# Later drain of the memory key/value stores, with the m_kv and m_nat staging buffers placed at a new SBUF address and the last memory transpose issued one product earlier

A Trainium2 kernel in raw Bass, reviewed for correctness before it was run.

## The reference

~~~python
import math
import jax
import jax.numpy as jnp
from jax import lax
import numpy as np
D_MODEL = 1024
BATCH = 1
SEQ = 1024
DEPTH = 1
DEC_BATCH = 8
DEC_SEQ = 16
PAST_LEN = 1024
CHUNK = 64
A_PAST_CHUNKS = 8
A_BAND = A_PAST_CHUNKS + 1
A_REACH = A_PAST_CHUNKS * CHUNK
N_HEADS_A = 8
HEAD_DIM_A = 64
WIDTH_A = N_HEADS_A * HEAD_DIM_A
REL_CLIP = 128
N_HEADS_B = 4
HEAD_DIM_B = 128
WIDTH_B = N_HEADS_B * HEAD_DIM_B
CONV_W = 4
B_CONV_DIM = 3 * WIDTH_B
N_HEADS_X = 4
HEAD_DIM_X = D_MODEL // N_HEADS_X
N_MEM = 256
D_FF = 2816
EPS = 1e-6
OFF_A = 0
OFF_B = OFF_A + 3 * WIDTH_A
OFF_Z = OFF_B + B_CONV_DIM
OFF_BETA = OFF_Z + WIDTH_B
OFF_DECAY = OFF_BETA + N_HEADS_B
OFF_GATE = OFF_DECAY + N_HEADS_B
N_IN = OFF_GATE + 2 * D_MODEL
kernel_name = 'hybrid_stream_band_attn_gated_delta_step'
def rmsnorm(x, g):
    xf = x.astype(jnp.float32)
    y = xf * lax.rsqrt(jnp.mean(xf * xf, axis=-1, keepdims=True) + EPS)
    return (y * g.astype(jnp.float32)).astype(x.dtype)
def l2norm(x):
    xf = x.astype(jnp.float32)
    return (xf * lax.rsqrt(jnp.sum(xf * xf, axis=-1, keepdims=True) + EPS)).astype(x.dtype)
def swiglu_ffn(x, g, w_gate, w_up, w_down):
    h = rmsnorm(x, g)
    return (jax.nn.silu(h @ w_gate) * (h @ w_up)) @ w_down
def rel_bias(table, d):
    idx = jnp.clip(d, -REL_CLIP, REL_CLIP) + REL_CLIP
    return table[:, idx].astype(jnp.float32)
def band_attention_prompt(q, k, v, table):
    bsz, s, h, dh = q.shape
    nc = s // CHUNK
    pad = ((0, 0), (A_REACH, 0), (0, 0), (0, 0))
    kp = jnp.pad(k, pad)
    vp = jnp.pad(v, pad)
    krel = jnp.arange(A_BAND * CHUNK) - A_REACH
    qrel = jnp.arange(CHUNK)
    bias = rel_bias(table, qrel[:, None] - krel[None, :])
    scale = HEAD_DIM_A ** -0.5
    def one_chunk(c):
        start = c * CHUNK
        qc = lax.dynamic_slice_in_dim(q, start, CHUNK, axis=1)
        kb = lax.dynamic_slice_in_dim(kp, start, A_BAND * CHUNK, axis=1)
        vb = lax.dynamic_slice_in_dim(vp, start, A_BAND * CHUNK, axis=1)
        sc = jnp.einsum('bqhd,bkhd->bhqk', qc, kb).astype(jnp.float32) * scale + bias
        valid = (start + krel) >= 0
        sc = jnp.where(valid[None, None, None, :], sc, -jnp.inf)
        p = jax.nn.softmax(sc, axis=-1).astype(v.dtype)
        return jnp.einsum('bhqk,bkhd->bqhd', p, vb)
    out = lax.map(one_chunk, jnp.arange(nc))
    return out.transpose(1, 0, 2, 3, 4).reshape(bsz, s, h, dh)
def band_attention_sample(q, k_new, v_new, k_cache, v_cache, table):
    t = q.shape[1]
    p_len = k_cache.shape[1]
    kk = jnp.concatenate([k_cache, k_new], axis=1)
    vv = jnp.concatenate([v_cache, v_new], axis=1)
    kpos = jnp.concatenate([jnp.arange(-p_len, 0), jnp.arange(t)])
    bias = rel_bias(table, jnp.arange(t)[:, None] - kpos[None, :])
    sc = jnp.einsum('bqhd,bkhd->bhqk', q, kk).astype(jnp.float32) * (HEAD_DIM_A ** -0.5) + bias
    p = jax.nn.softmax(sc, axis=-1).astype(vv.dtype)
    return jnp.einsum('bhqk,bkhd->bqhd', p, vv)
def causal_conv(x, prev, w):
    t = x.shape[1]
    xp = jnp.concatenate([prev, x], axis=1)
    y = xp[:, 0:t] * w[0]
    for j in range(1, CONV_W):
        y = y + xp[:, j:j + t] * w[j]
    return jax.nn.silu(y), xp[:, -(CONV_W - 1):]
def gated_delta_rule(q, k, v, g, beta, s0, blk):
    bsz, t, h, dk = q.shape
    dv = v.shape[-1]
    n = t // blk
    f32 = jnp.float32
    def blocks(a):
        return a.astype(f32).reshape(bsz, n, blk, h, -1).transpose(1, 0, 3, 2, 4)
    qc, kc, vc = blocks(q), blocks(k), blocks(v)
    gc = jnp.cumsum(blocks(g[..., None])[..., 0], axis=-1)
    bc = blocks(beta[..., None])[..., 0]
    incl = jnp.tril(jnp.ones((blk, blk), bool))
    strict = jnp.tril(jnp.ones((blk, blk), bool), -1)
    decay = jnp.exp(jnp.where(incl, gc[..., :, None] - gc[..., None, :], -jnp.inf))
    kbeta = kc * bc[..., None]
    a_mat = jnp.where(strict, jnp.einsum('nbhid,nbhjd->nbhij', kbeta, kc) * decay, 0.0) + jnp.eye(blk, dtype=f32)
    rhs = jnp.concatenate([vc * bc[..., None], kbeta * jnp.exp(gc)[..., None]], axis=-1)
    sol = lax.linalg.triangular_solve(a_mat, rhs, left_side=True, lower=True, unit_diagonal=True)
    u, w = sol[..., :dv], sol[..., dv:]
    intra = jnp.einsum('nbhid,nbhjd->nbhij', qc, kc) * decay
    qg = qc * jnp.exp(gc)[..., None]
    kdec = kc * jnp.exp(gc[..., -1:] - gc)[..., None]
    glast = jnp.exp(gc[..., -1])
    def step(s, xs):
        u_n, w_n, qg_n, intra_n, kdec_n, gl_n = xs
        v_n = u_n - jnp.einsum('bhlk,bhkv->bhlv', w_n, s)
        o = jnp.einsum('bhlk,bhkv->bhlv', qg_n, s) + jnp.einsum('bhij,bhjv->bhiv', intra_n, v_n)
        s = s * gl_n[..., None, None] + jnp.einsum('bhlk,bhlv->bhkv', kdec_n, v_n)
        return s, o
    s_fin, o = lax.scan(step, s0.astype(f32), (u, w, qg, intra, kdec, glast))
    o = o.transpose(1, 0, 3, 2, 4).reshape(bsz, t, h, dv)
    return o.astype(v.dtype), s_fin.astype(s0.dtype)
def token_mixers(h, lp, a_k_cache, a_v_cache, conv_prev, s0):
    bsz, t, _ = h.shape
    proj = h @ lp['w_in']
    def heads(cols, nh, hd):
        return cols.reshape(bsz, t, nh, hd)
    qa = heads(proj[..., OFF_A:OFF_A + WIDTH_A], N_HEADS_A, HEAD_DIM_A)
    ka = heads(proj[..., OFF_A + WIDTH_A:OFF_A + 2 * WIDTH_A], N_HEADS_A, HEAD_DIM_A)
    va = heads(proj[..., OFF_A + 2 * WIDTH_A:OFF_B], N_HEADS_A, HEAD_DIM_A)
    if a_k_cache is None:
        ya = band_attention_prompt(qa, ka, va, lp['a_rel_bias'])
        keep = min(A_REACH, t)
        new_k, new_v = ka[:, t - keep:], va[:, t - keep:]
    else:
        ya = band_attention_sample(qa, ka, va, a_k_cache, a_v_cache, lp['a_rel_bias'])
        new_k, new_v = ka, va
    xb, new_conv = causal_conv(proj[..., OFF_B:OFF_Z], conv_prev, lp['b_conv_w'])
    qb = l2norm(heads(xb[..., :WIDTH_B], N_HEADS_B, HEAD_DIM_B)) * (HEAD_DIM_B ** -0.5)
    kb = l2norm(heads(xb[..., WIDTH_B:2 * WIDTH_B], N_HEADS_B, HEAD_DIM_B))
    vb = heads(xb[..., 2 * WIDTH_B:], N_HEADS_B, HEAD_DIM_B)
    zb = heads(proj[..., OFF_Z:OFF_BETA], N_HEADS_B, HEAD_DIM_B)
    beta = jax.nn.sigmoid(proj[..., OFF_BETA:OFF_DECAY].astype(jnp.float32))
    decay_in = proj[..., OFF_DECAY:OFF_GATE].astype(jnp.float32) + lp['b_dt_bias'].astype(jnp.float32)
    g = -jnp.exp(lp['b_a_log'].astype(jnp.float32)) * jax.nn.softplus(decay_in)
    ob, new_s = gated_delta_rule(qb, kb, vb, g, beta, s0, min(CHUNK, t))
    ob = rmsnorm(ob, lp['b_out_norm']) * jax.nn.silu(zb)
    gate = jax.nn.sigmoid(proj[..., OFF_GATE:])
    merged = (gate[..., :D_MODEL] * (ya.reshape(bsz, t, WIDTH_A) @ lp['w_branch_a'])
              + gate[..., D_MODEL:] * (ob.reshape(bsz, t, WIDTH_B) @ lp['w_branch_b']))
    return merged @ lp['w_mix_out'], new_k, new_v, new_conv, new_s
def memory_kv(mem, g, wk, wv):
    m = rmsnorm(mem, g)
    bsz = mem.shape[0]
    mk = (m @ wk).reshape(bsz, N_MEM, N_HEADS_X, HEAD_DIM_X)
    mv = (m @ wv).reshape(bsz, N_MEM, N_HEADS_X, HEAD_DIM_X)
    return mk, mv
def cross_attention(x, g, wq, wo, mk, mv):
    bsz, t, _ = x.shape
    q = (rmsnorm(x, g) @ wq).reshape(bsz, t, N_HEADS_X, HEAD_DIM_X)
    sc = jnp.einsum('bqhd,bkhd->bhqk', q, mk).astype(jnp.float32) * (HEAD_DIM_X ** -0.5)
    p = jax.nn.softmax(sc, axis=-1).astype(mv.dtype)
    o = jnp.einsum('bhqk,bkhd->bqhd', p, mv).reshape(bsz, t, D_MODEL)
    return o @ wo
def trunk_layer(x, lp, mem_k, mem_v, a_k_cache, a_v_cache, conv_prev, s0):
    x = x + 0.5 * swiglu_ffn(x, lp['ffn1_norm'], lp['ffn1_w_gate'], lp['ffn1_w_up'], lp['ffn1_w_down'])
    mix, new_k, new_v, new_conv, new_s = token_mixers(rmsnorm(x, lp['mix_norm']), lp, a_k_cache, a_v_cache, conv_prev, s0)
    x = x + mix
    x = x + cross_attention(x, lp['xattn_norm'], lp['xattn_wq'], lp['xattn_wo'], mem_k, mem_v)
    x = x + 0.5 * swiglu_ffn(x, lp['ffn2_norm'], lp['ffn2_w_gate'], lp['ffn2_w_up'], lp['ffn2_w_down'])
    return x, new_k, new_v, new_conv, new_s
def setup_inputs(seed: int = 0) -> dict:
    key = jax.random.key(seed)
    keys = list(jax.random.split(key, 40))
    def nrm(shape, scale=1.0):
        return scale * jax.random.normal(keys.pop(), shape, jnp.float32)
    def gain(shape):
        return 1.0 + nrm(shape, 0.05)
    L = DEPTH
    a_len = min(A_REACH, PAST_LEN)
    dt = jnp.exp(jax.random.uniform(keys.pop(), (L, N_HEADS_B), jnp.float32, math.log(1e-3), math.log(1e-1)))
    a_init = jax.random.uniform(keys.pop(), (L, N_HEADS_B), jnp.float32, 1.0, 16.0)
    return {
        'x_prompt': nrm((BATCH, SEQ, D_MODEL)),
        'x_sample': nrm((DEC_BATCH, DEC_SEQ, D_MODEL)),
        'cache_a_k': nrm((L, DEC_BATCH, a_len, N_HEADS_A, HEAD_DIM_A)),
        'cache_a_v': nrm((L, DEC_BATCH, a_len, N_HEADS_A, HEAD_DIM_A)),
        'state_b_conv': nrm((L, DEC_BATCH, CONV_W - 1, B_CONV_DIM)),
        'state_b_s': nrm((L, DEC_BATCH, N_HEADS_B, HEAD_DIM_B, HEAD_DIM_B), 0.1),
        'cache_mem_k': nrm((L, DEC_BATCH, N_MEM, N_HEADS_X, HEAD_DIM_X)),
        'cache_mem_v': nrm((L, DEC_BATCH, N_MEM, N_HEADS_X, HEAD_DIM_X)),
        'mem_prompt': nrm((BATCH, N_MEM, D_MODEL)),
        'ffn1_norm': gain((L, D_MODEL)),
        'ffn1_w_gate': nrm((L, D_MODEL, D_FF), D_MODEL ** -0.5),
        'ffn1_w_up': nrm((L, D_MODEL, D_FF), D_MODEL ** -0.5),
        'ffn1_w_down': nrm((L, D_FF, D_MODEL), D_FF ** -0.5),
        'mix_norm': gain((L, D_MODEL)),
        'w_in': nrm((L, D_MODEL, N_IN), D_MODEL ** -0.5),
        'a_rel_bias': nrm((L, N_HEADS_A, 2 * REL_CLIP + 1), 0.5),
        'b_conv_w': nrm((L, CONV_W, B_CONV_DIM), CONV_W ** -0.5),
        'b_a_log': jnp.log(a_init),
        'b_dt_bias': dt + jnp.log(-jnp.expm1(-dt)),
        'b_out_norm': gain((L, HEAD_DIM_B)),
        'w_branch_a': nrm((L, WIDTH_A, D_MODEL), WIDTH_A ** -0.5),
        'w_branch_b': nrm((L, WIDTH_B, D_MODEL), WIDTH_B ** -0.5),
        'w_mix_out': nrm((L, D_MODEL, D_MODEL), D_MODEL ** -0.5),
        'xattn_norm': gain((L, D_MODEL)),
        'mem_norm': gain((L, D_MODEL)),
        'xattn_wq': nrm((L, D_MODEL, D_MODEL), D_MODEL ** -0.5),
        'xattn_wk': nrm((L, D_MODEL, D_MODEL), D_MODEL ** -0.5),
        'xattn_wv': nrm((L, D_MODEL, D_MODEL), D_MODEL ** -0.5),
        'xattn_wo': nrm((L, D_MODEL, D_MODEL), D_MODEL ** -0.5),
        'ffn2_norm': gain((L, D_MODEL)),
        'ffn2_w_gate': nrm((L, D_MODEL, D_FF), D_MODEL ** -0.5),
        'ffn2_w_up': nrm((L, D_MODEL, D_FF), D_MODEL ** -0.5),
        'ffn2_w_down': nrm((L, D_FF, D_MODEL), D_FF ** -0.5),
        'final_norm': gain((D_MODEL,)),
    }
def reference(x_prompt, x_sample, cache_a_k, cache_a_v, state_b_conv, state_b_s, cache_mem_k, cache_mem_v,
              mem_prompt, ffn1_norm, ffn1_w_gate, ffn1_w_up, ffn1_w_down, mix_norm, w_in, a_rel_bias,
              b_conv_w, b_a_log, b_dt_bias, b_out_norm, w_branch_a, w_branch_b, w_mix_out, xattn_norm,
              mem_norm, xattn_wq, xattn_wk, xattn_wv, xattn_wo, ffn2_norm, ffn2_w_gate, ffn2_w_up,
              ffn2_w_down, final_norm):
    xp, xs = x_prompt, x_sample
    bp = x_prompt.shape[0]
    p_a_k, p_a_v, p_b_conv, p_b_s, p_mem_k, p_mem_v = [], [], [], [], [], []
    s_a_k, s_a_v, s_b_conv, s_b_s = [], [], [], []
    for l in range(DEPTH):
        lp = {
            'ffn1_norm': ffn1_norm[l], 'ffn1_w_gate': ffn1_w_gate[l], 'ffn1_w_up': ffn1_w_up[l],
            'ffn1_w_down': ffn1_w_down[l], 'mix_norm': mix_norm[l], 'w_in': w_in[l],
            'a_rel_bias': a_rel_bias[l], 'b_conv_w': b_conv_w[l], 'b_a_log': b_a_log[l],
            'b_dt_bias': b_dt_bias[l], 'b_out_norm': b_out_norm[l], 'w_branch_a': w_branch_a[l],
            'w_branch_b': w_branch_b[l], 'w_mix_out': w_mix_out[l], 'xattn_norm': xattn_norm[l],
            'xattn_wq': xattn_wq[l], 'xattn_wo': xattn_wo[l], 'ffn2_norm': ffn2_norm[l],
            'ffn2_w_gate': ffn2_w_gate[l], 'ffn2_w_up': ffn2_w_up[l], 'ffn2_w_down': ffn2_w_down[l],
        }
        mk_p, mv_p = memory_kv(mem_prompt, mem_norm[l], xattn_wk[l], xattn_wv[l])
        conv0 = jnp.zeros((bp, CONV_W - 1, B_CONV_DIM), x_prompt.dtype)
        s_zero = jnp.zeros((bp, N_HEADS_B, HEAD_DIM_B, HEAD_DIM_B), x_prompt.dtype)
        xp, ak, av, cv, sb = trunk_layer(xp, lp, mk_p, mv_p, None, None, conv0, s_zero)
        p_a_k.append(ak)
        p_a_v.append(av)
        p_b_conv.append(cv)
        p_b_s.append(sb)
        p_mem_k.append(mk_p)
        p_mem_v.append(mv_p)
        xs, ak, av, cv, sb = trunk_layer(xs, lp, cache_mem_k[l], cache_mem_v[l], cache_a_k[l], cache_a_v[l],
                                         state_b_conv[l], state_b_s[l])
        s_a_k.append(ak)
        s_a_v.append(av)
        s_b_conv.append(cv)
        s_b_s.append(sb)
    y_prompt = rmsnorm(xp, final_norm)
    y_sample = rmsnorm(xs, final_norm)
    return (y_prompt, y_sample,
            jnp.stack(p_a_k), jnp.stack(p_a_v), jnp.stack(p_b_conv), jnp.stack(p_b_s),
            jnp.stack(p_mem_k), jnp.stack(p_mem_v),
            jnp.stack(s_a_k), jnp.stack(s_a_v), jnp.stack(s_b_conv), jnp.stack(s_b_s))
_drawn_inputs = setup_inputs
def setup_inputs(seed=0):
    import zlib
    import numpy as np
    out = dict(_drawn_inputs(seed))
    spreads = {}
    factors = {'b_out_norm': 3.638, 'xattn_norm': 8.0, 'ffn2_norm': 3.088}
    for name, (base, spread) in spreads.items():
        noise = np.random.default_rng([zlib.crc32(name.encode()), seed]).standard_normal(out[name].shape)
        drawn = base * np.exp(spread * noise) if base else spread * noise
        out[name] = jnp.asarray(drawn.astype(out[name].dtype))
    for name, factor in factors.items():
        out[name] = (out[name] * factor).astype(out[name].dtype)
    return out
~~~

## The kernel before

This version passed the check below.

Parts that the change does not touch are left out, as marked.

~~~python
from contextlib import ExitStack
import numpy as np
import concourse.bass as bass
from concourse import mybir
F32 = mybir.dt.float32
F32R = mybir.dt.float32r
ALU = mybir.AluOpType
ACT = mybir.ActivationFunctionType
AX_X = mybir.AxisListType.X
P = 128
D = 1024
KD = D // P
SEQ = 1024
DB, DS = 8, 16
T = SEQ + DB * DS
NT_TILES = T // P
THIRD = T // 3
FF = 2816
NFF = FF // P
HA, DHA, REACH, REL = 8, 64, 512, 128
HB, DHB, CW = 4, 128, 4
HX, DHX, NMEM = 4, 256, 256
WIN = REACH + P
NBIAS = WIN + P
PADP, PADS = SEQ + CW - 1, DS + CW - 1
PADDED = PADP + DB * PADS
NEG = -1e30
EPS = 1e-6
SBUF_END = 229376
RING = 3
NPS = 4
class Counter:
    def __init__(self, nc, ctx, name):
        self.sem = ctx.enter_context(nc.semaphore(name))
# ... lines 35 to 38 left out
def slot(j, turn):
    return 1 if turn % RING == 1 and j == turn - 1 else j % RING
def sharing(j, turn):
    return [u for u in range(turn) if slot(u, turn) == slot(j, turn)]
# ... lines 43 to 46 left out
def load_units(sp, k, first, turns, turn, at_turn=None, then=None):
    def one(i, j):
        back, last = last_use(j, turn)
        if not (isinstance(i, int) and i < back):
            sp.wait_ge(k.unit_split.sem, k.unit_split.at(turn * i + (last + 1 - turn * back)))
        sp.dma_start(k.w_raw[slot(j, turn)][:, :], k.units[turn * i + (first + j)])\
            .then_inc(k.raw_landed[slot(j, turn)].sem, 16)
    for j in range(turn):
        if j >= k.ahead:
            one(0, j)
        if at_turn and j == 0:
            at_turn(0)
        if then and j == RING - 1:
            then()
    if turns > 1:
# ... lines 62 to 73 left out
def split_units(pool, k, turns, jobs, first=None, left=None):
    turn = len(jobs)
    first = first or jobs
    def one(i, j):
        s, same = slot(j, turn), sharing(j, turn)
        back, last = last_use(j, turn)
        if not (isinstance(i, int) and i < back):
            used = first if isinstance(i, int) else jobs
            pool.wait_ge(k.dense_done.sem, k.dense_done.at(jobs[-1] * i + (used[last] - jobs[-1] * back)))
        elif left:
# ... lines 84 to 98 left out
    if k.split_ahead:
# ... lines 100 to 105 left out
        pool.tensor_tensor(k.w_lo[0][:, :], k.w_raw[0][:, :], k.w_hi[0][:, :].bitcast(F32),
                           ALU.subtract).then_inc(k.unit_split.sem, 1)
def product(pe, out, tiles, n0, n1):
    last = len(tiles) - 1
    for part in range(3):
        for i, (wh, wl, xh, xl) in enumerate(tiles):
            mm = pe.matmul(out, wl if part == 2 else wh, (xl if part == 1 else xh)[:, n0:n1],
                           start=(part == 0 and i == 0), stop=(part == 2 and i == last))
    return mm
def units_done(k, turns, turn):
    for u in range(turn):
        k.raw_landed[slot(u, turn)].base += 16 * turns
    for sig in (k.unit_hi, k.unit_split):
        sig.base += turns * turn
    k.next_unit += turns * turn
    k.phase += 1
# ... lines 122 to 158 left out
class Filler:
    PIECES = 3 * KD
# ... lines 161 to 186 left out
def ffn_phase(nc, k, name, norm, x, xh, xl, work, tail, bias_rows=None, memory=None):
# ... lines 188 to 192 left out
    JOBS = 36
    by_unit = [(u, n) for u in range(4) for n in range(3)]
    by_third = [(u, n) for n in range(3) for u in range(2)] + by_unit[6:]
    LAST = turns - 1
    def order_of(i):
        return by_third if norm and isinstance(i, int) and i == 0 else by_unit
    def sync(sp):
        load_units(sp, k, k.next_unit, turns, 6)
# ... lines 201 to 205 left out
    def tensor(pe):
        def turn(i):
            order = order_of(i)
            for g, (u, n) in enumerate(order):
                if n == 0:
                    pe.wait_ge(k.unit_split.sem, k.unit_split.at(6 * i + (u + 1)))
                if order is by_third and u == 0:
                    norm.wait_split(pe, n)
                if memory and isinstance(i, int) and i == 0:
                    memory.bank_free(pe, g)
                if g < NPS:
                    pe.wait_ge(k.x_added.sem, k.x_added.at(24 * i + (g + 1)))
                else:
                    u0, n0 = order[g - NPS]
                    if u0 % 2 == 0:
                        pe.wait_ge(k.gate_ready.sem, k.gate_ready.at(6 * i + (u0 // 2 * 3 + n0 + 1)))
                    else:
                        pe.wait_ge(k.gate_used.sem, k.gate_used.at(6 * i + (u0 // 2 * 3 + n0 + 1 + 3)))
                tiles = [(k.w_hi[u % RING][:, c * P:(c + 1) * P], k.w_lo[u % RING][:, c * P:(c + 1) * P],
                          xh[:, c, :], xl[:, c, :]) for c in range(KD)]
                mm = product(pe, k.ps[g % NPS][:, 0:THIRD], tiles, n * THIRD, (n + 1) * THIRD)
                mm.then_inc(k.dense_done.sem, 1)
                if order is by_third and g == 1:
                    norm.sums(pe, 2)
                if memory and isinstance(i, int) and i == 0 and g == 1:
                    memory.turn_last(pe)
            g = 12
            pe.wait_ge(k.unit_split.sem, k.unit_split.at(6 * i + 6))
            for n in range(3):
                pe.wait_ge(k.h_ready.sem, k.h_ready.at(6 * i + (3 + n + 1)))
                for d in range(KD):
                    if g >= 12 + NPS:
                        pe.wait_ge(k.x_added.sem, k.x_added.at(24 * i + (g - 12 + 1)))
                    elif g == 12:
                        pe.wait_ge(k.gate_ready.sem, k.gate_ready.at(6 * i + 6))
                    else:
                        pe.wait_ge(k.gate_used.sem, k.gate_used.at(6 * i + (g - 13 + 4 + 3)))
                    tiles = [(k.w_hi[1 + c][:, d * P:(d + 1) * P], k.w_lo[1 + c][:, d * P:(d + 1) * P],
                              h_hi[:, c, :], h_lo[:, c, :]) for c in range(2)]
                    mm = product(pe, k.ps[g % NPS][:, 0:THIRD], tiles, n * THIRD, (n + 1) * THIRD)
                    mm.then_inc(k.dense_done.sem, 1)
                    g += 1
                    if isinstance(i, int) and i == LAST and n >= 1 and d == 4:
                        tail.sums(pe, n - 1)
        if memory:
            memory.norm_split(pe)
        turn(0)
        with pe.Fori(1, LAST) as i:
            turn(i)
        turn(LAST)
    def scalar(act):
# ... lines 257 to 259 left out
                for n in range(3):
                    g = at[2 * c, n]
                    act.wait_ge(k.dense_done.sem, k.dense_done.at(JOBS * i + (g + 1)))
                    act.wait_ge(k.gate_used.sem, k.gate_used.at(6 * i + (3 * c + n + 1)))
                    act.activation(gate[:, n, :], k.ps[g % NPS][:, 0:THIRD], ACT.Silu)\
                        .then_inc(k.gate_ready.sem, 1)
        def third_added(n):
            act.wait_ge(k.x_added.sem, k.x_added.at(24 * LAST + NPS + 8 * (n + 1)))
        if memory:
            memory.norm_split(act)
        if bias_rows:
            bias_rows.load(act)
        if norm:
            norm.square(act, 2)
            norm.root(act, 2)
            norm.upper(act, 2)
        if bias_rows:
            act.wait_ge(k.unit_split.sem, k.unit_split.at(3))
            bias_rows.store(act)
        turn(0)
        with act.Fori(1, turns) as i:
            turn(i)
        if bias_rows:
            bias_rows.stored(act)
        act.preload_act_table_set("natural_log_exp_and_others")
        third_added(0)
        tail.square(act, 0)
        tail.root(act, 0)
        third_added(1)
        tail.square(act, 1)
        if tail.out is None:
            tail.upper(act, 0)
        tail.root(act, 1)
    def vector(dve):
        def turn(i):
            at = {un: g for g, un in enumerate(order_of(i))}
            for c in range(2):
                for n in range(3):
                    g = at[2 * c + 1, n]
                    j = 3 * c + n
                    cols = slice(n * THIRD, (n + 1) * THIRD)
                    dve.wait_ge(k.dense_done.sem, k.dense_done.at(JOBS * i + (g + 1)))
                    dve.wait_ge(k.gate_ready.sem, k.gate_ready.at(6 * i + (j + 1)))
                    up = k.ps[g % NPS][:, 0:THIRD]
                    dve.tensor_tensor(hid[:, j % 2, :], up, gate[:, n, :], ALU.mult).then_inc(k.hid_made.sem, 1)
                    dve.tensor_tensor(h_hi[:, c, cols], up, gate[:, n, :], ALU.mult)\
                        .then_inc(k.gate_used.sem, 1)
                    dve.wait_ge(k.hid_made.sem, k.hid_made.at(6 * i + (j + 1)))
                    dve.wait_ge(k.gate_used.sem, k.gate_used.at(6 * i + (j + 1 + 3)))
# ... lines 309 to 311 left out
            for n in range(3):
                for d in range(KD):
# ... lines 314 to 317 left out
                    g += 1
                    if isinstance(i, int) and i == LAST and 12 + 13 < g <= 12 + 21:
                        tail.scale_chunk(dve, 0, g - 26)
                        if g == 33 and tail.out is None:
                            tail.lower_both(dve, 0)
        if norm:
# ... lines 324 to 336 left out
    k.x_added.base += 24 * turns
    for sig in (k.gate_used, k.gate_ready, k.hid_made, k.h_ready):
        sig.base += 6 * turns
    return stage
class NormSignals:
# ... lines 342 to 347 left out
class Norm:
# ... lines 349 to 382 left out
    def scale(self, dve, n):
        s, b = self.s, n % 2
        if n >= 2 and self.out is None:
            dve.wait_ge(s.nsplit[0].sem, s.nsplit[0].at(n - 1))
            dve.wait_ge(s.nsplit[1].sem, s.nsplit[1].at(n - 1))
# ... lines 388 to 439 left out
    def done(self):
        s, nb = self.s, self.nb
        for sig, n in ((s.nsq, 2), (s.ntotal, 1), (s.nln, 1), (s.nrinv, 1), (s.nscaled, 2)):
            sig.base += n * nb
        if self.out is None:
            for sig, n in ((s.nhi, 2), (s.nsplit[0], 1), (s.nsplit[1], 1)):
                sig.base += n * nb
        else:
            for b in range(2):
# ... lines 449 to 470 left out
class Core:
    def __init__(self, nc, ctx):
# ... lines 473 to 488 left out
        self.psum = ctx.enter_context(nc.psum_tensor("psum", [P, 8, 512], F32))
# ... lines 490 to 512 left out
        self.ya_stored = self.counter("ya_stored", 16)
        self.kv_slot = [self.counter(f"slot_stored{b}", 32) for b in range(2)]
        self.score_read = self.counter("score_read", 2)
        self.merged, self.gated = self.counter("merged", 2), self.counter("gated")
# ... lines 517 to 582 left out
class BiasRows:
# ... lines 584 to 593 left out
    def store(self, act):
        act.wait_ge(self.k.rows_made.sem, self.k.rows_made.at(1))
        act.dma_start(self.k.bias_dram[:, 0:HA * NBIAS], self.rows[:].rearrange("p h m -> p (h m)"))\
            .then_inc(self.k.rows_stored.sem, 16)
    def stored(self, act):
        act.wait_ge(self.k.rows_stored.sem, self.k.rows_stored.at(16))
def attention_phase(nc, k, norm, decay, xh, xl, x, x_to, work):
# ... lines 601 to 617 left out
    PAIRS, ND = HA // 2, 2
    stash = sb("a_stash", [P, 2, PADDED])
    ys = bias_s[:, 0:2 * P]
    TILES = (0, 1, 2, 3, None, 4, 5, 6, 7)
    STEPS, SAMPLE, FULL = len(TILES), TILES.index(None), 4
    filler = Filler(3, 4, [14, 8, 18, 8, 20, 8, 22, 8] + [26, 8] * 5 + [12])
    DONE = 9 + filler.count
# ... lines 625 to 771 left out
    def scalar(act):
        def evacuate(i, g):
# ... lines 774 to 776 left out
            if n == 0:
                act.wait_ge(k.kv_slot[u % 2].sem, k.kv_slot[u % 2].at(32 * i + (16 * (u // 2) + 32)))
            if u == 3:
                act.activation(row[:, n * THIRD:(n + 1) * THIRD], src[:, 0:THIRD], ACT.Copy)\
# ... lines 781 to 789 left out
            if n == 2:
                act.wait_ge(k.evacuated.sem, k.evacuated.at(DONE * i + (g + 1 + ND)))
                act.dma_start(k.proj_dram[4 * i + u], row).then_inc(k.kv_slot[u % 2].sem, 16)
        def load_bias(i):
            act.wait_ge(k.valued.sem, k.valued.at(STEPS * i + 1))
# ... lines 795 to 904 left out
        for b in range(2):
            act.wait_ge(k.kv_slot[b].sem, k.kv_slot[b].at(32 * PAIRS + 32))
    def vector(dve):
        decay.split_weights(dve)
# ... lines 909 to 923 left out
        def pair(i):
            dve.wait_ge(k.evacuated.sem, k.evacuated.at(DONE * i + ((7 if isinstance(i, int) else 3) + ND)))
            for h in range(2):
                hp = slice(64 * h, 64 * h + 64)
# ... lines 928 to 987 left out
MASKS = ("upto", "upto16", "future", "future16", "same16")
# ... lines 989 to 997 left out
PLAN_START, PLAN_NORM, PLAN_GROUP, PLAN_BEFORE, PLAN_LEVEL, PLAN_W, PLAN_STEP, PLAN_LAST = \
    82, 5, 16, 10, 2, 8, 5, 9
FIRST_TAP = 2
class Decay:
    def __init__(self, nc, k):
        NM = 12
# ... lines 1004 to 1122 left out
def delta_phase(nc, k, decay, xh, xl, work):
# ... lines 1124 to 1143 left out
    DT = sb("b_DT", [P, T])
    wT = alias("b_wT", [P, T], at[0] - 4 * T)
    NT = sb("b_NT", [P, T])
    u = alias("b_u", [P, T], at[0] - 4 * T)
    intra = sb("b_intra", [P, T])
    S = sb("b_S", [P, 2, P])
# ... lines 1150 to 1159 left out
    ND = 2
    LV = 18
    START, NORM, GROUP, BEFORE, LEVEL = 0, 1, 7, 10, 11
    W, STEP, END, LAST = LEVEL + LV, LEVEL + LV + 3, LEVEL + LV + 11, LEVEL + LV + 12
# ... lines 1164 to 1313 left out
    def scalar(act):
        def evacuate(i, place):
            evacuate_these(i, filler.finished(place))
        def evacuate_these(i, products):
            for g in products:
                act.wait_ge(k.dense_done.sem, k.dense_done.at(12 * i + (g + 1)))
                b = g % 2
                act.wait_ge(k.kv_slot[b].sem, k.kv_slot[b].at(96 * i + (16 * (g // 2) + 32)))
                act.activation(stash[:, b, :], k.ps[g % ND][:, 0:THIRD], ACT.Copy).then_inc(k.evacuated.sem, 1)
                act.wait_ge(k.evacuated.sem, k.evacuated.at(12 * i + (g + 1 + ND)))
                act.dma_start(k.gate_dram[4 * i + g // 3][:, third(g % 3)], stash[:, b, :])\
                    .then_inc(k.kv_slot[b].sem, 16)
        with act.Fori(0, HB) as i:
            first = filler.finished(START)
# ... lines 1328 to 1416 left out
        for b in range(2):
            act.wait_ge(k.kv_slot[b].sem, k.kv_slot[b].at(96 * HB + 32))
    def vector(dve):
        dve.memset(wz, 0.0)
# ... lines 1421 to 1570 left out
            turn(i, False)
        turn(HB - 1, True)
    stage = Stage(k, sync, gpsimd, tensor, scalar, vector)
    units_done(k, HB, 4)
    for b in range(2):
        k.kv_slot[b].base += 96 * HB
    for c in range(3):
        k.pad_landed[c].base += 16 * HB
    k.z_landed.base += 16 * HB
    for sig, n in ((k.evacuated, 12), (k.dense_done, 12), (k.squared, 9), (k.lned, 9), (k.sq_summed, 9), (k.rooted, 9),
                   (k.per_ready, 1), (k.decayed, 3), (k.scaled, 3), (k.rows_spread, 3), (k.l2_done, 6), (k.grams, 3),
                   (k.kv_turned, 3), (k.y_started, 3), (k.y_turned, 3), (k.x_started, 3), (k.masked_level, LV),
                   (k.p1_ready, LV), (k.p1_done, LV), (k.level_done, LV), (k.corrected, LV), (k.w_ready, 3),
                   (k.u_ready, 3), (k.wu_done, 3), (k.s_ready, 9), (k.ws_done, 9), (k.o_copied, 9), (k.qg_ready, 3),
                   (k.vw_ready, 9), (k.kv_done, 9), (k.o_done, 9), (k.s_loaded, 48), (k.wz_ready, 1), (k.v8_ready, 1),
                   (k.pad_ready, 3), (k.silued, 4), (k.convolved, 3), (k.eg_ready, 3), (k.dt_args, 3), (k.dt_ready, 3),
                   (k.s_final, 1), (k.s_out, 32), (k.conv_loaded, 32), (k.conv_stored, 16), (k.o_scaled, 3), (k.o_normed, 3), (k.yb_stored, 16), (k.tap, 9),
                   (k.nt_made, 3), (k.first_mask, 3), (k.s_decayed, 1)):
        sig.base += n * HB
    return stage
class MemoryEnd:
    def __init__(self, nc, k, norm, work):
        self.k, self.norm = k, norm
        self.kv = nc.alloc_sbuf_tensor_at("m_kv", [P, 2, NMEM], F32, offset=work)
    def norm_split(self, eng):
        for sig in self.norm.s.nsplit:
            eng.wait_ge(sig.sem, sig.at(0))
    def bank_free(self, pe, g):
        k = self.k
        if g < 2:
            pe.wait_ge(k.evacuated.sem, k.evacuated.at(g + 1))
        elif g < 4:
            pe.wait_ge(k.pt_ready.sem, k.pt_ready.at(g - 3))
    def turn_last(self, pe):
        k = self.k
        pe.wait_ge(k.evacuated.sem, k.evacuated.at(2))
        for h in range(2):
            mm = pe.transpose(k.ps[3][:, h * P:(h + 1) * P], self.kv[:, 1, h * P:(h + 1) * P], k.ident[:, :])
        mm.then_inc(k.turned.sem, 1)
def memory_phase(nc, k, own_norm, norm, xh, xl, work, end):
    kv = end.kv
    nat = nc.alloc_sbuf_tensor_at("m_nat", [P, 2, NMEM], F32, offset=work + 8 * NMEM)
    pe_norm = {3: [lambda pe: norm.sums(pe, 0)], 5: [lambda pe: norm.sums(pe, 1)], 7: [lambda pe: norm.sums(pe, 2)]}
    act_norm = {0: [lambda act: norm.square(act, 0)], 1: [lambda act: norm.square(act, 1)],
                2: [lambda act: norm.square(act, 2)], 4: [lambda act: norm.root(act, 0), lambda act: norm.upper(act, 0)],
                6: [lambda act: norm.root(act, 1), lambda act: norm.upper(act, 1)],
                8: [lambda act: norm.root(act, 2), lambda act: norm.upper(act, 2)]}
    UNITS = 2 * KD
    def sync(sp):
        load_units(sp, k, k.next_unit, 1, UNITS)
    def gpsimd(pool):
        for j in range(UNITS):
            s = slot(j, UNITS)
            pool.wait_ge(k.unit_hi.sem, k.unit_hi.at(j + 1))
            if j >= RING:
                pool.wait_ge(k.dense_done.sem, k.dense_done.at(last_use(j, UNITS)[1] + 1))
            pool.tensor_tensor(k.w_lo[s][:, :], k.w_raw[s][:, :], k.w_hi[s][:, :].bitcast(F32), ALU.subtract)\
                .then_inc(k.unit_split.sem, 1)
    def tensor(pe):
        own_norm.tensor(pe)
        for h in range(2):
            pe.wait_ge(own_norm.s.nsplit[h].sem, own_norm.s.nsplit[h].at(1))
        def turn(j):
            pe.wait_ge(k.evacuated.sem, k.evacuated.at(j + 1 + 2))
            for h in range(2):
                mm = pe.transpose(k.ps[2 + j % 2][:, h * P:(h + 1) * P], kv[:, j % 2, h * P:(h + 1) * P],
                                  k.ident[:, :])
            mm.then_inc(k.turned.sem, 1)
        for j in range(UNITS):
            s = slot(j, UNITS)
            pe.wait_ge(k.unit_split.sem, k.unit_split.at(j + 1))
            pe.wait_ge(k.evacuated.sem, k.evacuated.at(j + 1))
            tiles = [(k.w_hi[s][:, c * P:(c + 1) * P], k.w_lo[s][:, c * P:(c + 1) * P], xh[:, c, :], xl[:, c, :])
                     for c in range(KD)]
            product(pe, k.ps[j % 2][:, 0:NMEM], tiles, 0, NMEM).then_inc(k.dense_done.sem, 1)
            if j >= 1:
                turn(j - 1)
            for step in pe_norm.get(j, []):
                step(pe)
    def scalar(act):
        def unit_upper(j):
            s = slot(j, UNITS)
            act.wait_ge(k.raw_landed[s].sem, k.raw_landed[s].at(16 * (sharing(j, UNITS).index(j) + 1)))
            if j >= RING:
                act.wait_ge(k.dense_done.sem, k.dense_done.at(last_use(j, UNITS)[1] + 1))
            act.activation(k.w_hi[s][:, :], k.w_raw[s][:, :], ACT.Copy).then_inc(k.unit_hi.sem, 1)
        own_norm.scalar(act)
        act.wait_ge(k.x_loaded.sem, k.x_loaded.at(16))
        for j in range(2):
            unit_upper(j)
        for j in range(UNITS + 1):
            if j + 2 < UNITS:
                unit_upper(j + 2)
            if j < UNITS:
                act.wait_ge(k.dense_done.sem, k.dense_done.at(j + 1))
                act.wait_ge(k.kv_slot[j % 2].sem, k.kv_slot[j % 2].at(32 * (j // 2) + 32))
                act.activation(kv[:, j % 2, :], k.ps[j % 2][:, 0:NMEM], ACT.Copy).then_inc(k.evacuated.sem, 1)
                act.wait_ge(k.evacuated.sem, k.evacuated.at(j + 1 + 2))
                act.dma_start(k.mem_out[j], kv[:, j % 2, :]).then_inc(k.kv_slot[j % 2].sem, 16)
            if j >= 1:
                act.wait_ge(k.turned.sem, k.turned.at(j))
                act.activation(nat[:, (j - 1) % 2, :], k.ps[2 + (j - 1) % 2][:, 0:NMEM], ACT.Copy)\
                    .then_inc(k.pt_ready.sem, 1)
                act.wait_ge(k.pt_ready.sem, k.pt_ready.at(j))
                act.dma_start(k.mem_turned[j - 1], nat[:, (j - 1) % 2, :]).then_inc(k.kv_slot[(j - 1) % 2].sem, 16)
            for step in act_norm.get(j, []):
                step(act)
        for b in range(2):
            act.wait_ge(k.kv_slot[b].sem, k.kv_slot[b].at(32 * (UNITS // 2) + 32))
    def vector(dve):
        own_norm.vector(dve, both=True)
        dve.wait_ge(k.x_loaded.sem, k.x_loaded.at(16))
        norm.vector(dve, both=True)
    stage = Stage(k, sync, gpsimd, tensor, scalar, vector)
    own_norm.done()
    norm.done()
    units_done(k, 1, UNITS)
    k.x_loaded.base += 16
    n = UNITS
    for sig in (k.dense_done, k.evacuated, k.turned, k.pt_ready):
        sig.base += n
    for b in range(2):
        k.kv_slot[b].base += 16 * n
    return stage
def job_order(units):
    return [(u, n) for n in range(3) for u in range(RING)] + [(u, n) for u in range(RING, units) for n in range(3)]
def used_after(order, per_job):
    return tuple(per_job * (1 + max(j for j, (u, _) in enumerate(order) if u == m)) for m in range(KD))
def load_third(eng, k, st, sources, n):
    if n >= 2:
        eng.wait_ge(k.third_split.sem, k.third_split.at(2 * (n - 1)))
    for c, src in sources:
        eng.dma_start(st[n % 2][:, c:c + 4, :], src[:, :, n * THIRD:(n + 1) * THIRD])\
# ... lines 1704 to 1721 left out
def merge_phase(nc, k, sources, yh, yl, hi, lo, work, stage):
# ... lines 1723 to 1728 left out
    JOBS = len(order)
# ... lines 1730 to 1750 left out
    def scalar(act):
        def load(j):
            m, n = order[j]
            for ab in range(2):
                act.dma_start(gt[:, j % 2, ab, :], k.gate_dram[8 * ab + m][:, n * THIRD:(n + 1) * THIRD])\
                    .then_inc(k.kv_slot[j % 2].sem, 16)
        def gates(j):
            act.wait_ge(k.kv_slot[j % 2].sem, k.kv_slot[j % 2].at(32 * (j // 2) + 32 + 32))
            act.activation(gt[:, j % 2], gt[:, j % 2], ACT.Sigmoid).then_inc(k.gate_sigmoid.sem, 1)
        load(0)
# ... lines 1761 to 1795 left out
    k.dense_done.base += 2 * JOBS
    for sig in (k.merged, k.gated, k.gate_sigmoid, k.merged_hi, k.merged_split):
        sig.base += JOBS
    for b in range(2):
        k.kv_slot[b].base += 16 * JOBS
    return stage
def residual_phase(nc, k, x, xh, xl, tail, sources=None, work=None, x_from=None):
    front = RING if sources else 0
    BACK = KD - RING
    order = [(u, n) for n in range(3) for u in range(front)] + [(u, n) for u in range(front, BACK) for n in range(3)] + \
        [(u, n) for n in range(3) for u in range(BACK, KD)]
    SUMMED = {3 * BACK + RING: 0, 3 * BACK + 2 * RING: 1}
# ... lines 1808 to 1816 left out
    def tensor(pe):
        for j, (m, n) in enumerate(order):
            if n == 0:
                pe.wait_ge(k.unit_split.sem, k.unit_split.at(m + 1))
            if sources and m < RING:
                pe.wait_ge(k.third_split.sem, k.third_split.at(2 * n + 2))
            pe.wait_ge(k.x_added.sem, k.x_added.at(j + 1))
# ... lines 1824 to 1846 left out
    def vector(dve):
# ... lines 1848 to 1850 left out
        for j, (m, n) in enumerate(order):
            if sources and j == RING:
                third_lower(dve, k, st, xh, xl, 2)
            dve.wait_ge(k.dense_done.sem, k.dense_done.at(j + 1))
            if x_from is not None and n == 0:
                dve.wait_ge(k.x_landed[m].sem, k.x_landed[m].at(16))
            xs = x[:, m, n * THIRD:(n + 1) * THIRD]
# ... lines 1858 to 1866 left out
    if x_from is not None:
        for c in range(KD):
            k.x_landed[c].base += 16
    for sig in (k.dense_done, k.x_added):
        sig.base += len(order)
    return stage
def cross_phase(nc, k, norm, xh, xl, room1, room2):
    at = {1: room1, 2: room2}
    def sb(name, room, shape):
        t = nc.alloc_sbuf_tensor_at(name, shape, F32, offset=at[room])
        at[room] += (4 * int(np.prod(shape[1:])) + 31) // 32 * 32
        return t
    q, qn = sb("x_q", 1, [P, 2, T]), sb("x_q_next", 1, [P, 2, T])
    mk, mv = sb("x_mk", 1, [P, 2, NMEM]), sb("x_mv", 1, [P, 2, 2, P])
    qz = sb("x_qz", 1, [P, 2, DB, 32])
    sk = sb("x_sk", 2, [P, 2, DB, NMEM])
    sv = [sb("x_sv0", 1, [P, 4, 2, DHX]), sb("x_sv1", 2, [P, 4, 2, DHX])]
    sc, pt = sb("x_sc", 1, [P, 2, NMEM]), sb("x_pt", 1, [P, 2, 2, P])
    oc = sb("x_o", 2, [P, 2, 2, P])
    nmax, rsum, rinv = (sb(n, 2, [P, 2]) for n in ("x_nmax", "x_rsum", "x_rinv"))
    STEPS = 9
    READ = STEPS + 1
# ... lines 1889 to 1896 left out
    def tensor(pe):
        def scores(i, s):
            pe.wait_ge(k.score_read.sem, k.score_read.at(STEPS * i + (s + 1)))
            o = bank(2, s)
            if s < 8:
                for c in range(2):
                    mm = pe.matmul(o[:, 0:NMEM], q[:, c, s * P:(s + 1) * P], mk[:, c, :], start=(c == 0),
                                   stop=(c == 1))
            else:
# ... lines 1906 to 1979 left out
    def scalar(act):
# ... lines 1981 to 1994 left out
        def turn(i, fill):
# ... lines 1996 to 2006 left out
            def exps(s):
# ... lines 2008 to 2010 left out
                b = s % 2
                act.activation(sc[:, b, :], bank(2, s)[:, 0:NMEM], ACT.Exp, bias=nmax[:, b:b + 1],
                               accum_out=rsum[:, b:b + 1]).then_inc(k.score_read.sem, 1)
            def copy_turned(s):
                act.wait_ge(k.turned.sem, k.turned.at(STEPS * i + (s + 1)))
                if s >= 2:
                    act.wait_ge(k.valued.sem, k.valued.at(STEPS * i + (s - 1 + 1)))
                act.activation(pt[:, s % 2].rearrange("p j c -> p (j c)"), bank(4, s)[:, 0:NMEM], ACT.Copy)\
                    .then_inc(k.pt_ready.sem, 1)
            def copy_o(s):
# ... lines 2021 to 2023 left out
                else:
                    act.wait_ge(k.ys_turned.sem, k.ys_turned.at(i + 1))
                act.wait_ge(k.kv_slot[b].sem, k.kv_slot[b].at(16 * (5 - b) * i + (16 * (s // 2) + 32)))
                if s < 8:
                    act.activation(oc[:, b], bank(6, s)[:, 0:2 * P].rearrange("p (c t) -> p c t", c=2), ACT.Copy)\
# ... lines 2029 to 2037 left out
                act.dma_start(k.o_dram[bass.ds(2 * i, 2), :, s * P:(s + 1) * P].rearrange("c p t -> p c t"), oc[:, b])\
                    .then_inc(k.kv_slot[b].sem, 16)
            def copy_streams():
                act.wait_ge(k.valued.sem, k.valued.at(STEPS * i + 10))
# ... lines 2042 to 2062 left out
        for b in range(2):
            act.wait_ge(k.kv_slot[b].sem, k.kv_slot[b].at(16 * (5 - b) * HX + 32))
    def vector(dve):
        norm.scale(dve, 2)
# ... lines 2067 to 2069 left out
        with dve.Fori(0, HX) as i:
# ... lines 2071 to 2081 left out
            def logits(s):
                dve.wait_ge(k.scored.sem, k.scored.at(STEPS * i + (s + 1)))
                if s >= 2:
                    dve.wait_ge(k.score_read.sem, k.score_read.at(STEPS * i + (s - 1 + 2)))
                dve.tensor_reduce(nmax[:, s % 2:s % 2 + 1], bank(2, s)[:, 0:NMEM], AX_X, ALU.max, negate=True)\
                    .then_inc(k.maxed.sem, 1)
            def normalise(s):
# ... lines 2089 to 2102 left out
    k.qbd_zero.base += 1
    for sig, n in ((k.dense_done, 6), (k.evacuated, 6), (k.scored, STEPS), (k.maxed, STEPS), (k.score_read, STEPS),
                   (k.inverted, STEPS), (k.normed, STEPS), (k.turned, STEPS), (k.pt_ready, STEPS), (k.valued, STEPS),
                   (k.o_read, READ), (k.ys_turned, 1), (k.a_loaded, 32), (k.streams_loaded, 80), (k.qbd_ready, 1), (k.q_moved, 2),
                   (k.kv_slot[0], 80), (k.kv_slot[1], 64)):
        sig.base += n * HX
    return stage
OUTPUTS = {"y_out": (KD, P, T), "a_k_out": (4, P, T), "a_v_out": (4, P, T), "conv_out": (HB, P, 3, (DB + 1) * (CW - 1)),
           "p_s_out": (HB, P, P), "s_s_out": (HB, P, DB, P), "mem_out": (2 * KD, P, NMEM)}
SCRATCH = {"bias_dram": (P, HA * NBIAS + 256), "ya_dram": (4, P, T), "yb_dram": (4, P, T), "x_dram": (KD, P, T),
           "proj_dram": (4 * HB, P, PADDED), "gate_dram": (2 * KD, P, T), "mem_turned": (2 * KD, P, NMEM), "o_dram": (KD, P, T)}
def by_frame(a):
    return a.rearrange("c p t -> p c t")
def hybrid_layer(nc, io):
    with ExitStack() as ctx:
# ... lines 2118 to 2130 left out
        k.bias_dram_flat = k.bias_dram.rearrange("p m -> (p m)")
        big = KD * T * 4
        r1 = k.arena
        r2 = r1 + 2 * big
        def split_pair(name, at):
            return (nc.alloc_sbuf_tensor_at(name + "_hi", [P, KD, T], F32R, offset=at),
                    nc.alloc_sbuf_tensor_at(name + "_lo", [P, KD, T], F32R, offset=at + big))
        xh1, xl1 = split_pair("x1", r1)
        xh2, xl2 = split_pair("x2", r2)
        x_early = nc.alloc_sbuf_tensor_at("x_early", [P, KD, T], F32, offset=r2)
        x_late = nc.alloc_sbuf_tensor_at("x_late", [P, KD, T], F32, offset=r1)
        mem = nc.alloc_sbuf_tensor_at("mem", [P, KD, NMEM], F32, offset=r2 + big)
        mh, ml = (nc.alloc_sbuf_tensor_at(n, [P, KD, NMEM], F32R, offset=r2 + big + 4 * KD * NMEM * (1 + j))
                  for j, n in enumerate(("mem_hi", "mem_lo")))
        def gain(n):
            return k.gains[:, n * KD:(n + 1) * KD]
        with nc.Block() as block:
            @block.sync
            def _(sp):
                for dst, src in ((mem[:], by_frame(k.memt)), (k.gains[:], k.gains_dram), (k.ident[:], k.ident_dram)):
                    sp.dma_start(dst, src).then_inc(k.loaded.sem, 16)
                sp.dma_start(x_early[:], by_frame(k.xt)).then_inc(k.x_loaded.sem, 16)
                sp.wait_ge(k.loaded.sem, k.loaded.at(48))
                for s, n in k.tokens:
                    sp.sem_inc(s.sem, n)
            @block.vector
            def _(dve):
                dve.memset(k.ones[:, :], 1.0)
                dve.memset(k.eps[:, :], EPS)
                dve.memset(k.zero[:, :], 0.0)
        k.loaded.base += 48
        def norm(name, x, n, hi, lo, squares_at, work, rinv_at=None, out=None):
            return Norm(nc, k, k.norm[(int(name[1]) - 1) % 2], name, x, gain(n), hi, lo, work, T, THIRD, squares_at, rinv_at, out)
        work = r2 + big + 12 * KD * NMEM
        n1 = norm("n1", x_early, 0, xh1, xl1, r1, work + 16 * NMEM)
        memory_end = MemoryEnd(nc, k, n1, work)
        memory = memory_phase(nc, k, Norm(nc, k, k.memory_norm, "nm", mem, gain(4), mh, ml, work + 16 * NMEM, NMEM, NMEM,
                                          r2 + big + 4 * KD * NMEM),
                              n1, mh, ml, work, memory_end)
        work = r2 + big
        n2 = norm("n2", x_early, 1, xh1, xl1, r1, work + 23 * T)
        ffn1 = ffn_phase(nc, k, "f1", None, x_early, xh1, xl1, work, n2, BiasRows(nc, k, work + 23 * T), memory_end)
        decay = Decay(nc, k)
        attention = attention_phase(nc, k, n2, decay, xh1, xl1, x_early, k.x_dram, r2)
        delta = delta_phase(nc, k, decay, xh1, xl1, r2)
        merge = merge_phase(nc, k, [(0, by_frame(k.ya_dram)), (4, by_frame(k.yb_dram))], xh1, xl1, xh2, xl2, r2 + 2 * big,
                            (r2, r2 + big))
        work = r1 + big
        n3 = norm("n3", x_late, 2, xh2, xl2, r2, r2 + 2 * big, work)
        mix = residual_phase(nc, k, x_late, xh2, xl2, n3, x_from=k.x_dram)
        cross = cross_phase(nc, k, n3, xh2, xl2, work, r2 + 2 * big)
        o = by_frame(k.o_dram)
        n4 = norm("n4", x_late, 3, xh2, xl2, r2, r2 + 2 * big, work + 24 * T)
        wo = residual_phase(nc, k, x_late, xh2, xl2, n4, sources=[(0, o[:, 0:4]), (4, o[:, 4:8])], work=work)
        n5 = norm("n5", x_late, 5, None, None, r2, r2 + 2 * big, work + 24 * T, out=by_frame(k.y_out))
        ffn2 = ffn_phase(nc, k, "f2", n4, x_late, xh2, xl2, work, n5)
        last = last_norm_phase(nc, k, n5)
        run_stages(nc, memory, ffn1, attention)
        run_stages(nc, delta)
        run_stages(nc, merge)
# ... lines 2191 to 2214 left out
def kernel(**inputs):
# ... lines 2216 to 2224 left out
    arrays = {
# ... lines 2226 to 2240 left out
        "state_s": a["state_b_s"].transpose(1, 2, 0, 3),
        "mem_k": a["cache_mem_k"].reshape(DB, NMEM, HX, 2, P).transpose(2, 4, 3, 0, 1),
        "mem_v": a["cache_mem_v"].reshape(DB, 2, P, HX, DHX).transpose(3, 2, 0, 1, 4),
    }
    arrays = {n: np.ascontiguousarray(v) for n, v in arrays.items()}
    nc = bacc.Bacc("TRN2", target_bir_lowering=False, num_devices=1)
    io = {n: nc.dram_tensor(n, v.shape, F32, kind="ExternalInput").ap() for n, v in arrays.items()}
    for n, shape in OUTPUTS.items():
        io[n] = nc.dram_tensor(n, shape, F32, kind="ExternalOutput").ap()
    for n, shape in SCRATCH.items():
        io[n] = nc.dram_tensor(n, shape, F32, kind="Internal").ap()
# ... lines 2252 to 2259 left out
    conv = r["conv_out"].reshape(HB, P, 3, DB + 1, CW - 1).transpose(3, 4, 2, 0, 1).reshape(DB + 1, CW - 1, -1)
    mk, mv = (r["mem_out"][n * KD:(n + 1) * KD].reshape(D, NMEM).T.reshape(1, 1, NMEM, HX, DHX) for n in range(2))
    keep = min(REACH, SEQ)
    return (yp.reshape(1, SEQ, D), ys.reshape(DB, DS, D),
# ... lines 2264 to 2268 left out
~~~

## The change

The memory phase used to end with ScalarE waiting for its last key and value stores before the first feed-forward block could use that engine. The change moves the wait to the end of ffn1's ScalarE stream, so the stores overlap the feed-forward work. `m_kv` and `m_nat` move to `r2 + big + 47 * T`, beyond the feed-forward buffers and the tail norm, because they now stay live through ffn1. The last transpose is also issued after the first feed-forward product instead of the second, so its result is copied and stored sooner.

~~~diff
--- before.py
+++ after.py
@@ -226,9 +226,9 @@
                 mm = product(pe, k.ps[g % NPS][:, 0:THIRD], tiles, n * THIRD, (n + 1) * THIRD)
                 mm.then_inc(k.dense_done.sem, 1)
                 if order is by_third and g == 1:
                     norm.sums(pe, 2)
-                if memory and isinstance(i, int) and i == 0 and g == 1:
+                if memory and isinstance(i, int) and i == 0 and g == 0:
                     memory.turn_last(pe)
             g = 12
             pe.wait_ge(k.unit_split.sem, k.unit_split.at(6 * i + 6))
             for n in range(3):
@@ -280,8 +280,10 @@
         with act.Fori(1, turns) as i:
             turn(i)
         if bias_rows:
             bias_rows.stored(act)
+        if memory:
+            memory.stored(act)
         act.preload_act_table_set("natural_log_exp_and_others")
         third_added(0)
         tail.square(act, 0)
         tail.root(act, 0)
@@ -1591,8 +1593,9 @@
 class MemoryEnd:
     def __init__(self, nc, k, norm, work):
         self.k, self.norm = k, norm
         self.kv = nc.alloc_sbuf_tensor_at("m_kv", [P, 2, NMEM], F32, offset=work)
+        self.nat = nc.alloc_sbuf_tensor_at("m_nat", [P, 2, NMEM], F32, offset=work + 8 * NMEM)
     def norm_split(self, eng):
         for sig in self.norm.s.nsplit:
             eng.wait_ge(sig.sem, sig.at(0))
     def bank_free(self, pe, g):
@@ -1606,11 +1609,13 @@
         pe.wait_ge(k.evacuated.sem, k.evacuated.at(2))
         for h in range(2):
             mm = pe.transpose(k.ps[3][:, h * P:(h + 1) * P], self.kv[:, 1, h * P:(h + 1) * P], k.ident[:, :])
         mm.then_inc(k.turned.sem, 1)
+    def stored(self, act):
+        for sig in self.k.kv_slot:
+            act.wait_ge(sig.sem, sig.at(32))
 def memory_phase(nc, k, own_norm, norm, xh, xl, work, end):
-    kv = end.kv
-    nat = nc.alloc_sbuf_tensor_at("m_nat", [P, 2, NMEM], F32, offset=work + 8 * NMEM)
+    kv, nat = end.kv, end.nat
     pe_norm = {3: [lambda pe: norm.sums(pe, 0)], 5: [lambda pe: norm.sums(pe, 1)], 7: [lambda pe: norm.sums(pe, 2)]}
     act_norm = {0: [lambda act: norm.square(act, 0)], 1: [lambda act: norm.square(act, 1)],
                 2: [lambda act: norm.square(act, 2)], 4: [lambda act: norm.root(act, 0), lambda act: norm.upper(act, 0)],
                 6: [lambda act: norm.root(act, 1), lambda act: norm.upper(act, 1)],
@@ -1674,10 +1679,8 @@
                 act.wait_ge(k.pt_ready.sem, k.pt_ready.at(j))
                 act.dma_start(k.mem_turned[j - 1], nat[:, (j - 1) % 2, :]).then_inc(k.kv_slot[(j - 1) % 2].sem, 16)
             for step in act_norm.get(j, []):
                 step(act)
-        for b in range(2):
-            act.wait_ge(k.kv_slot[b].sem, k.kv_slot[b].at(32 * (UNITS // 2) + 32))
     def vector(dve):
         own_norm.vector(dve, both=True)
         dve.wait_ge(k.x_loaded.sem, k.x_loaded.at(16))
         norm.vector(dve, both=True)
@@ -2162,9 +2165,9 @@
         def norm(name, x, n, hi, lo, squares_at, work, rinv_at=None, out=None):
             return Norm(nc, k, k.norm[(int(name[1]) - 1) % 2], name, x, gain(n), hi, lo, work, T, THIRD, squares_at, rinv_at, out)
         work = r2 + big + 12 * KD * NMEM
         n1 = norm("n1", x_early, 0, xh1, xl1, r1, work + 16 * NMEM)
-        memory_end = MemoryEnd(nc, k, n1, work)
+        memory_end = MemoryEnd(nc, k, n1, r2 + big + 47 * T)
         memory = memory_phase(nc, k, Norm(nc, k, k.memory_norm, "nm", mem, gain(4), mh, ml, work + 16 * NMEM, NMEM, NMEM,
                                           r2 + big + 4 * KD * NMEM),
                               n1, mh, ml, work, memory_end)
         work = r2 + big
~~~

## The check

The check is the build for the chip, then a run in the instruction-level simulator with its race detector on. The run must end, and the outputs must be finite and agree with the reference within bounds. The ways it can end:

A. it passes
B. a data race: two accesses to the same memory (SBUF, PSUM or DRAM) that nothing orders, a PSUM bank conflict among them
C. a semaphore race: a wait that different increments can meet, or an increment or clear that is not ordered with a wait and can change what the wait sees
D. deadlock or hang: instructions wait on each other for ever, whether the build finds the cycle, the simulator stops, or the run times out
E. NaN or inf turns up in an output or on the way
F. wrong values: finite, but they differ from the reference by more than the check allows
G. a read of memory that was never written or still holds another tile's data, or an access out of bounds
H. the build refuses the kernel: no space, an operand or instruction that the hardware rules do not allow, or a check of the builder such as low-precision accumulation
I. the chip stops the program with an error

## The review, before the run

**Deferred store wait: safe.** Each memory job adds 16 to `kv_slot[j % 2]` for `mem_out` and later 16 for `mem_turned`. Over 16 jobs each slot therefore gains 256. The old wait was `at(32 * 8 + 32)` on the old base. The new one is `at(32)` after `k.kv_slot[b].base += 16 * n`, which is the same absolute value. Only ScalarE issues these DMAs, and ffn1 adds nothing to the slots. Attention's ScalarE code follows the wait in program order. `mem_turned` is needed only by the later cross phase.

**Earlier `turn_last`: safe.**
- It waits for `evacuated.at(2)`, which is job 15's copy into `kv[:, 1]`.
- That copy depends on PE product 15, already issued, so there is no cycle.
- Bank `ps[3]` last held turn 13. ScalarE copied it out and waited for its `pt_ready` before job 15's evacuation.
- Product g=3 still waits for `pt_ready.at(0)`, which is the copy of this transpose.

**New address against ffn1: safe.** `hid`, `gate`, `h_hi` and `h_lo` appear to need about 22.67T bytes from `r2 + big`. Bias rows take 8·768·4 = 24576 bytes from 23T and end at 51072. `m_kv` starts at 47T = 54144. `m_nat` ends at 58240. Cross's `room2` allocations imply `r1` is at most about 55200, so the end stays below `SBUF_END`.

**New address against the memory phase: least trusted.** The n1 norm also runs in this phase, and its work area did not move: `n1 = norm("n1", x_early, 0, xh1, xl1, r1, work + 16 * NMEM)`. Relative to `r2 + big`, it begins at 24576 + 4096 = 28672.

The Norm constructor is not shown, so its size must be inferred.
- `scale` uses `b = n % 2` and, for n=2, waits for the first third's split. This points to two scaled buffers of 8·384 floats, 24576 bytes in all.
- The reciprocal root takes a separate `rinv_at` for n3 to n5, whose work area at `r2 + 2 * big` is short. Without that argument it most naturally follows the scaled buffers. Two thirds of it take 3072 bytes.
- The total is 27648 = 24T, so n2 at 23T ends exactly at 47T. That matches the chosen constant.

By the same size, n1 spans 28672 to 56320.
- `m_kv` spans 54144 to 56192 and lies wholly inside that range.
- `kv[:, 0]` is 54144–55168, `rinv` buffer 0 is 53248–54784 and buffer 1 is 54784–56320.
- The first 128 bytes of `m_nat` overlap as well.
- A single-buffered `rinv` would still reach 54784 and overlap `kv[:, 0]`.

Now the timing. At j=4 ScalarE copies into `kv[:, 0]` and starts `act.dma_start(k.mem_out[j], kv[:, j % 2, :])`. In the same trip `act_norm[4]` runs `norm.root(act, 0)`, which writes `rinv` buffer 0.
- The slot wait protecting `kv[:, 0]` comes only at j=6, so the DMA read is not ordered before the root write.
- PE reads `kv[:, 0]` in `turn(4)`, after product 5. It waits only for the evacuation, and nothing makes `root` wait for that transpose.
- At j=6 `root(1)` and the next use of `kv[:, 0]` repeat the conflict.

The old layout had no such overlap: `kv` and `nat` filled exactly the 4096 bytes below n1's work area. The race detector should report this before any output is compared. Without a detector, the memory keys and values would be corrupted.

**Other places.** The memory norm shares n1's base but is only 256 wide, so even two buffers end by 47104. Shapes and dtypes of `kv` and `nat` are unchanged, and no arithmetic changed. Every byte read from them is written first by the evacuation or the turned copy.

The remaining doubt is the hidden Norm layout. The version passes only if n1's work fits in 25472 bytes.

A 0.16, B 0.74, C 0.02, D 0.01, E 0.01, F 0.03, G 0.01, H 0.01, I 0.01.
Forecast: B.

## The result

The version failed with a data race.

~~~text
RaceCondition: Single-core race (core 0)
WRITE(n1_rinv_112) without proper synchronization with prior op READ(m_kv_114) that updates slot_stored0 to 112, but this WRITE only waited on slot_stored0 >= 96. The prior op is SDMA packets on HWDGE queue of Activation (qActDynamicHW) engines 0,1,2,3,4,5,6,7,8,9,10,11,12,13,14,15 (#7 on engine 0).
Prior Instruction I-4756 : ACT DMACopy wait:S[evacuated]>=7 out=[dt.float32@mem_out_set+131072:[[256, 128], [1, 256]]] in=[dt.float32@m_kv_114_set:[[512, 128], [1, 256]]] queue=qActDynamicHW mode=Copy oob_is_err=True cce_op=AluOpType.bypass single_packet=False ant_dge_precooked=True  update:S[slot_stored0]+=16
Current Instruction I-4762 : ACT Activation wait:S[norm0_total]>=1 out=[dt.float32@n1_rinv_112_set:[[768, 128], [1, 384]]] in=[dt.float32@psum_set+2048:[[4096, 128], [1, 384]], dt.float32@eps_51_set:[[1, 128], [1, 1]], 0.0009765625, 0] func=ActivationFunctionType.Ln  update:S[norm0_ln]++1
~~~

## The repair

A later version passed the same check. Against the failing version:

~~~diff
--- before.py
+++ after.py
@@ -2160,19 +2160,19 @@
             def _(dve):
                 dve.memset(k.ones[:, :], 1.0)
                 dve.memset(k.eps[:, :], EPS)
                 dve.memset(k.zero[:, :], 0.0)
         k.loaded.base += 48
         def norm(name, x, n, hi, lo, squares_at, work, rinv_at=None, out=None):
             return Norm(nc, k, k.norm[(int(name[1]) - 1) % 2], name, x, gain(n), hi, lo, work, T, THIRD, squares_at, rinv_at, out)
         work = r2 + big + 12 * KD * NMEM
         n1 = norm("n1", x_early, 0, xh1, xl1, r1, work + 16 * NMEM)
-        memory_end = MemoryEnd(nc, k, n1, r2 + big + 47 * T)
+        memory_end = MemoryEnd(nc, k, n1, r2 + big + 49 * T)
         memory = memory_phase(nc, k, Norm(nc, k, k.memory_norm, "nm", mem, gain(4), mh, ml, work + 16 * NMEM, NMEM, NMEM,
                                           r2 + big + 4 * KD * NMEM),
                               n1, mh, ml, work, memory_end)
         work = r2 + big
         n2 = norm("n2", x_early, 1, xh1, xl1, r1, work + 23 * T)
         ffn1 = ffn_phase(nc, k, "f1", None, x_early, xh1, xl1, work, n2, BiasRows(nc, k, work + 23 * T), memory_end)
         decay = Decay(nc, k)
         attention = attention_phase(nc, k, n2, decay, xh1, xl1, x_early, k.x_dram, r2)
         delta = delta_phase(nc, k, decay, xh1, xl1, r2)
~~~

## Why

**The fault.** The new line `memory_end = MemoryEnd(nc, k, n1, r2 + big + 47 * T)` puts `m_kv` and `m_nat` on bytes that the n1 norm uses during the memory phase. The line above it, `n1 = norm("n1", x_early, 0, xh1, xl1, r1, work + 16 * NMEM)`, did not move.

Offsets here are in bytes from `r2 + big`, with T = 1152.
- `m_kv` has 2 · 256 floats and starts at 54144. `kv[:, 0]` is 54144–55168 and `kv[:, 1]` is 55168–56192.
- n1's work area starts at 24576 + 4096 = 28672.
- The message gives `n1_rinv` a row of 768 floats, which is two buffers of 384, or 3072 bytes.
- If two scaled buffers of 8 · 384 floats come first, `n1_rinv` starts at 53248 and its buffer 0 ends at 54784. That overlaps `kv[:, 0]` by 640 bytes.

n2 starts at 23T = 26496, and by the same size it ends at 54144, which is 47T. So 47T clears the tail norm of ffn1 but not n1, whose base is 2176 bytes higher.

**The order of events.** Both accesses fall in trip j = 4 of ScalarE's memory loop.
- The operand `mem_out_set+131072` is 4 · 128 · 256 elements, so the DMA is `mem_out[4]`. Its wait `evacuated>=7` is `at(j + 1 + 2)`.
- `slot_stored0` starts at 32. It is raised by `mem_out[0]` to 48, `mem_turned[0]` to 64, `mem_out[2]` to 80, `mem_turned[2]` to 96 and `mem_out[4]` to 112.
- In that trip ScalarE had waited for `at(32 * (j // 2) + 32)`, which is 96. It next waits on this slot at j = 6, for 128.
- At the end of the trip, `act_norm[4]` runs `norm.root(act, 0)`. Its `Ln` writes buffer 0 of `n1_rinv`; the wait printed on that instruction is `norm0_total>=1`, which says nothing about the store.

The write is therefore ordered after the issue of the store but not after its completion. This is the reported pair: an update to 112 against a wait of 96.

In the version before, `kv` and `nat` filled 24576–28672, directly below n1's work area, so the same instruction order was harmless.

**The repair.** Its one changed line moves the pair to `r2 + big + 49 * T`. `m_kv` then starts at 56448, which is 128 bytes above the 56320 computed for n1's end, and `m_nat` ends at 60544. The two tensors no longer share bytes, so no ordering between them is needed. That cures the fault rather than hiding it from the detector.

The deferred wait (`memory.stored(act)`), the removed loop at the end of the memory phase, the earlier `turn_last` and the shared `nat` are unchanged in the passing version. They have nothing to do with the failure. The move out of the old gap was a precaution: with the wait deferred, the last stores can run into ffn1, where `BiasRows` and n2 start at 26496, inside the old `kv`/`nat` range.

**Not settled.** The inside of `Norm` is left out, so the base 53248 is an inference. The overlap report alone puts buffer 0's start between 52608 and 55168. If the passing run means that `n1_rinv` ends by 56448, the start is at most 53376, and 53248 fits. The run stops at the first pair, so the other conflicts implied by the addresses are not shown. An example is `root(1)` against `kv[:, 0]`.

## On a chip

It can do harm on a chip: the store of `mem_out[4]` and the transpose that reads `kv[:, 0]` could pick up logarithms from `n1_rinv`. The overlap and the missing wait rest on the code and the tool message. The Trainium skill's "DMA: Bandwidth & Descriptors" says that only the full completion count of the semaphore shows that a transfer is done; whether bytes are actually lost depends on timing that no run shows.

## The review in hindsight

The review was right, and its pair is the one reported. The deciding step was to set the moved tensors against the allocation that stayed: "The n1 norm also runs in this phase, and its work area did not move". It then sized the hidden `Norm` from two scaled buffers and two thirds of the reciprocal root, and noticed that 24T placed at 23T ends exactly at 47T. The trip followed: at j=4 the `mem_out` DMA is started, `norm.root(act, 0)` writes buffer 0, and "The slot wait protecting `kv[:, 0]` comes only at j=6".

It did not write out the semaphore values. Four earlier increments of 16 on a start of 32 give 96, and `mem_out[4]` makes 112, the numbers in the message.

One sentence claims too much: "Without a detector, the memory keys and values would be corrupted." The code shows that they could be. Whether the DMA reads before or after the `Ln` write is a matter of timing.

## What to carry to other kernels

When a buffer gets a hand-chosen address because it must live longer, check the new range against everything live in the phase that already used it, as well as in the phase it now reaches into. A constant that clears one instance of a work area need not clear another instance with a higher base: here n2, by the inferred size, ended at 47T while n1 reached past it. For a staging buffer read by a DMA, find the next wait that can pass only with that DMA's full increment, counting every DMA that shares the semaphore. A compute engine's write to those bytes is not ordered with the DMA's read just because it comes after the start of the DMA, even when it comes from the engine that issued the DMA; it has to be ordered after such a wait, or after something else that shows the read done, such as the full increment of a later DMA of the same queue on the same SDMA engines.
